# A change to a kernel

A Trainium2 kernel in raw Bass. Each change is traced through the code before it is run; then its result is given, and at the end why.

## The inputs

From the reference program:

~~~python
D_MODEL = 1024
BATCH = 1
SEQ = 256
DEPTH = 1
GRID_W = 64
CTX_LEN = 256
N_MIXERS = 4
N_MOD = 6
EPS = 1e-6
FFN_HIDDEN = -(-8 * D_MODEL // (3 * 256)) * 256
GLA_HEADS = 4
GLA_QK = D_MODEL // 2
GLA_VD = D_MODEL
GLA_DK = GLA_QK // GLA_HEADS
GLA_DV = GLA_VD // GLA_HEADS
GLA_RANK = 16
GLA_GATE_NORM = 16.0
GLA_CHUNK = 64
GLA_IN = 2 * GLA_QK + GLA_VD + D_MODEL + 2 * GLA_RANK
HY_SHORT = 3
HY_BANDS = 16
HY_EMB = 1 + 2 * HY_BANDS
HY_FILTER_DIM = 64
HY_DECAY_TARGET = 1e-2
HY_FAST_DECAY = 0.3
HY_SLOW_DECAY = 1.5
ML_HEADS = 4
ML_INNER = 2 * D_MODEL
ML_DH = ML_INNER // ML_HEADS
ML_BLOCK = 4
ML_NBLOCKS = ML_INNER // ML_BLOCK
ML_CONV = 3
ML_CHUNK = 64
S5_GROUP = 16
S5_GROUPS = D_MODEL // S5_GROUP
S5_STATE = 64
S5_DT_MIN = 1e-3
S5_DT_MAX = 1e-1
N_GLA = (DEPTH + 3) // N_MIXERS
N_HY = (DEPTH + 2) // N_MIXERS
N_ML = (DEPTH + 1) // N_MIXERS
N_S5 = DEPTH // N_MIXERS
CHUNK = 64
A_HEADS = 8
A_DK = 128
A_DV = 128
A_CONV = 4
A_W = A_HEADS * A_DV
B_HEADS = 16
def setup_inputs(seed=0):
    out = dict(first_inputs(seed))
    for name, value in second_inputs(seed + 1).items():
        if name != "x":
            out[name + "_2"] = value
    return out
def setup_inputs(seed=0):
    import zlib
    import numpy as np
    out = dict(_drawn_inputs(seed))
    spreads = {}
    factors = {'gla_norm_g': 5.529,
     'b_ada_2': 3.086,
     'b_gate_2': 8.0,
     'a_log_2': 5.908,
     'norm_a_2': 8.0,
     'rel_bias_2': 5.005,
     'ln1_b_2': 2.781,
     'b_conv_ffn_2': 7.932,
     'ln2_b_2': 2.849}
    for name, (base, spread) in spreads.items():
        noise = np.random.default_rng([zlib.crc32(name.encode()), seed]).standard_normal(out[name].shape)
        drawn = base * np.exp(spread * noise) if base else spread * noise
        out[name] = jnp.asarray(drawn.astype(out[name].dtype))
    for name, factor in factors.items():
        out[name] = (out[name] * factor).astype(out[name].dtype)
    return out
~~~

## The kernel

This version passes the check below. Parts that the changes do not touch are left out, as marked.

~~~python
from contextlib import ExitStack
import concourse.bass as bass
from concourse import mybir
import numpy as np
F32 = mybir.dt.float32
F32R = mybir.dt.float32r
I32 = mybir.dt.int32
ALU = mybir.AluOpType
ACT = mybir.ActivationFunctionType
AX_X = mybir.AxisListType.X
P = 128
D = 1024
KT = D // P
T = 256
# ... lines 15 to 20 left out
DH, DDK = 8, 128
BH, BDH = 16, 64
# ... lines 23 to 26 left out
RAW, PARTS, TURNS = 6, 4, 4
LAYERS = [("mod_first", "R", 8), ("gla_k", "SAA", 2), ("gla_v", "SAA", 4), ("gla_q", "S", 2),
          ("gla_r", "S", 4), ("gla_out", "SA", 4), ("ffn_in", "SA", 22),
          ("ffn_out", "SA", 2), ("ffn_out_rest", "S", 9), ("qkv", "S", 12), ("z", "S", 4),
          ("band_q", "S", 4), ("band_k", "S", 4), ("band_v", "S", 4), ("gates", "S", 8),
          ("branch_a", "S", 4), ("branch_b", "S", 4), ("mix", "S", 4), ("up", "S", 22),
          ("down", "S", 11)]
def plan_stream():
    stream, first, count_of = [], {}, {"S": 0, "R": 0, "A": 0}
    turn = 0
    for layer, pattern, count in LAYERS:
        first[layer] = (count_of["S"], turn)
        for _ in range(count):
            for kind in pattern:
# ... lines 41 to 47 stand in the diff
           ("ln2_g_2", 8), ("ln2_b_2", 8), ("conv_ffn_2", 132), ("b_conv_ffn_2", 44)]
COL, NCOL = {}, 0
for _name, _n in COLUMNS:
# ... lines 51 to 53 left out
N_SPLIT = sum(count * pattern.count("S") for _, pattern, count in LAYERS)
# ... lines 55 to 72 left out
    [("solve_copied", 9)],
]
FILL = {"q_sums": 4, "k_sums": 8, "gates_spread": 12, "betas_spread": 14, ("products", 0): 16, (0, 0): 20, (0, 5): 21,
# ... lines 76 to 81 stand in the diff
    with ExitStack() as ctx:
        def sb(name, shape, dt=F32, scope=ctx):
            return scope.enter_context(nc.sbuf_tensor(name, shape, dt))
        signals = {}
        def S(name):
            if name not in signals:
                signals[name] = ctx.enter_context(nc.semaphore(name))
            return signals[name]
        PB = ctx.enter_context(nc.psum_tensor("panel_banks", [P, TURNS, 512], F32))
# ... lines 91 to 119 left out
        def col(name, i=0, n=1):
            return cols[:, COL[name] + i:COL[name] + i + n]
        with ExitStack() as scope:
            hhi = sb("act_hi", [P, 16, T], F32R, scope)
            hlo = sb("act_lo", [P, 16, T], F32R, scope)
# ... lines 125 to 145 left out
        with ExitStack() as scope:
# ... lines 147 to 151 left out
            g_x = take(8, 2 * T)
# ... lines 153 to 156 left out
            g_e3 = take(8, 2 * T)
# ... lines 158 to 183 left out
        with ExitStack() as scope:
# ... lines 185 to 200 left out
            h3 = take(KT, T, at_=m_at + 10240)
# ... lines 202 to 208 left out
            od = take(DH, T, at_=m_at + 4096)
# ... lines 210 to 215 left out
            ga = take(16, T, at_=m_at + 14336)
            ya = take(KT, T, at_=m_at + 18432)
            yb = take(KT, T, at_=m_at + 20480)
            ob = take(KT, T, at_=m_at + 22528)
        block = ctx.enter_context(nc.Block())
        @block.sync
        def _(sp):
# ... lines 223 to 233 left out
        def _(pool):
            made = [0]
            def step(ins):
# ... lines 237 to 281 left out
        def _(pe):
            split = [0]
            turn = [0]
# ... lines 285 to 289 left out
            def take_turn():
                t = turn[0]
                turn[0] += 1
                if t >= TURNS:
                    pe.wait_ge(S("panel_evacuated"), t - TURNS + 1)
                return t % TURNS
# ... lines 296 to 301 left out
            def quarter(j, h, m, b, x_unit, nf=1, ready=None):
# ... lines 303 to 310 left out
                if m:
                    ins.then_inc(S("multiplied"), 1)
            def panel(j, x_unit, nf=1, ready=None):
                b = [take_turn() for _ in range(nf)]
                for h in range(2):
                    open_half(j, h)
                    for m in range(2):
                        quarter(j, h, m, b, x_unit, nf, ready)
# ... lines 319 to 326 left out
            def token_panel(j, x_unit, tiles):
                b = [take_turn() for _ in range(len(tiles) // 2)]
                for h in range(2):
# ... lines 330 to 332 left out
                    ins.then_inc(S("multiplied"), 1)
# ... lines 334 to 371 left out
            pair = lambda k: 2 * k
# ... lines 373 to 377 left out
            for i in range(8):
                if i >= 3:
                    pe.wait_ge(S("gate_biased"), i - 2)
# ... lines 381 to 390 left out
            pe.wait_ge(S("gate_biased"), 8)
# ... lines 392 to 409 left out
            pe.wait_ge(S("panel_evacuated"), 18)
# ... lines 411 to 449 left out
            def norm_part(name, count, r, src, bank=0, signal="norm_sum"):
                pe.wait_ge(S(name), count + r + 1)
# ... lines 452 to 456 left out
            single = lambda k: k
# ... lines 458 to 471 left out
            for i in range(22):
                panel(j, single, ready=None if i else "h2_lo")
# ... lines 474 to 486 stand in the diff
                                             start=(f == 0 and m % 2 == 0), stop=(f == FT - 1))
                        ins.then_inc(S("multiplied"), 1)
                    j += 1
                return j
            j = project_hidden(j, first["ffn_out"][1], "hidden_lo")
# ... lines 492 to 494 left out
            for i in range(12):
                panel(j, single, ready=None if i else "h3_lo")
# ... lines 497 to 516 left out
            def fill(step):
                while filled[0] < FILL.get(step, 0):
                    q = filled[0]
                    if q % 4 == 0:
# ... lines 521 to 527 stand in the diff
                        if q % 2:
                            ins.then_inc(S("multiplied"), 1)
                    filled[0] += 1
            for i in range(4):
                if i == 3:
                    qk_norm(0)
                panel(j, single)
                j += 1
            fill("q_sums")
# ... lines 537 to 562 left out
            for t in range(2):
# ... lines 564 to 574 left out
                for p, (name, lhs, rhs) in enumerate(steps):
                    for sem, count in SOLVE_WAITS[p]:
                        pe.wait_ge(S(sem), count + t * SOLVE_COUNTS[sem])
                    bank = 2 * (p % 2)
# ... lines 579 to 631 left out
                    ins.then_inc(S("state_step"), 1)
            j += 12
            pe.wait_ge(S("delta_squares"), 4)
# ... lines 635 to 640 stand in the diff
                r = slice(BDH * (h % 2), BDH * (h % 2) + BDH)
                if h >= 2:
                    pe.wait_ge(S("band_shifted"), 2 * (h - 1))
                pe.matmul(MB[:, h % 2, 0:P], bq[r, h // 2, 0:P], bk[r, h // 2, 0:P], start=True, stop=True)
                pe.matmul(MB[:, h % 2, P:384], bq[r, h // 2, P:T], bk[r, h // 2, :], start=True, stop=True)\
                    .then_inc(S("band_scores"), 1)
            def band_values(h):
                pe.wait_ge(S("band_probs"), h + 1)
                if h >= 2:
                    pe.wait_ge(S("probs_turned"), h - 1)
                for n in range(3):
# ... lines 652 to 661 stand in the diff
                          skip_group_check=True).then_inc(S("band_out"), 1)
            band_scores(0)
            band_scores(1)
            for h in range(BH):
                band_values(h)
# ... lines 667 to 677 stand in the diff
                panel(j, upper)
                j += 1
            pe.wait_ge(S("ob_lo"), 1)
            for _ in range(4):
                panel(j, single)
                j += 1
            for i in range(4):
                panel(j, upper, ready=None if i else "merged_lo")
# ... lines 686 to 701 left out
        def _(act):
            def exp_table():
                act.preload_act_table_set("natural_log_exp_and_others")
# ... lines 705 to 713 left out
            def then(ins):
                steps[0] += 1
                ins.then_inc(S("act_step"), 1)
                act.wait_ge(S("act_step"), steps[0])
            def upper_half(v):
                while done[0] <= min(v, 2 * N_SPLIT - 1):
# ... lines 720 to 722 left out
                    if v_ >= PARTS:
                        act.wait_ge(S("multiplied"), v_ - PARTS + 1)
# ... lines 725 to 727 left out
            def upper_parts(j):
                upper_half(2 * j + 1)
            def product(j):
                upper_half(2 * j + 4)
                act.wait_ge(S("multiplied"), 2 * j + 2)
            def factor(out_, sums, n, which, name):
                then(act.activation(out_, sums, ACT.Ln, scale=1.0 / n, bias=eps[:, which:which + 1]))
                act.activation(out_, out_, ACT.Exp, scale=-0.5).then_inc(S(name), 1)
# ... lines 736 to 740 left out
            exp_table()
# ... lines 742 to 746 left out
            for a in range(N_ROWS):
                if a == TURNS:
                    act.wait_ge(S("norm_sum"), 1)
# ... lines 750 to 755 stand in the diff
                    .then_inc(S("h1_hi"), 1)
            for k in range(KT):
                for s in range(2):
                    act.wait_ge(S("h1_scaled"), 2 * k + s + 1)
                    o = h1[:, k, s * T:s * T + T]
                    ins = act.activation(o, o, ACT.Identity, bias=modc[:, k, s:s + 1])
# ... lines 762 to 768 left out
            for i in range(2):
                product(j)
                for m in range(2):
                    act.activation(g_k[:, 2 * i + m, :], PB[:, (2 * j + m) % TURNS, :], ACT.Copy)\
                        .then_inc(S("panel_evacuated"), 1)
                upper_parts(j + 2)
                j += 1
            for i in range(4):
                product(j)
                for m in range(2):
                    act.activation(g_v[:, 2 * m:2 * m + 2, i * GDV:i * GDV + GDV],
                                   PB[:, (2 * j + m) % TURNS, :].rearrange("p (a b) -> p a b", a=2), ACT.Copy)\
# ... lines 781 to 793 stand in the diff
                nonlocal turn
                turn += 1
                return PB[:, (turn - 1) % TURNS, :]
            def pair(b):
                return b.rearrange("p (a b) -> p a b", a=2)
            for i in range(2):
                product(j)
                act.activation(g_q[:, 2 * i:2 * i + 2, :], pair(bank()), ACT.Copy).then_inc(S("panel_evacuated"), 1)
                upper_parts(j + 2)
                j += 1
            act.wait_ge(S("cumulated"), 1)
            act.activation(g_e1, g_x[:, :, 0:T], ACT.Exp, scale=1 / 16).then_inc(S("gate_exp"), 1)
            act.activation(g_e2, g_x[:, :, 0:T], ACT.Exp, scale=-1 / 16).then_inc(S("gate_exp"), 1)
            upper_parts(j + 2)
            act.wait_ge(S("end_diff"), 1)
            act.activation(g_e3, g_e3, ACT.Exp, scale=1 / 16).then_inc(S("gate_exp"), 1)
            for i in range(4):
                product(j)
                act.activation(g_r[:, 2 * i:2 * i + 2, :], pair(bank()), ACT.Silu).then_inc(S("panel_evacuated"), 1)
# ... lines 813 to 815 left out
            for n in range(8):
                t, half = (2, 3, 0, 1)[n // 2], n % 2
                act.wait_ge(S("keys_transposed"), n + 1)
                act.activation(g_kt[:, t, half * 4:half * 4 + 4, :].rearrange("p a b -> p (a b)"),
                               MB[:, n % 4, :], ACT.Copy).then_inc(S("keys_turned"), 1)
# ... lines 821 to 828 left out
            def upper_tiles(name, src, done_name, base=0, ready=0, bias=None):
                for k in range(KT):
# ... lines 831 to 833 left out
                    else:
                        ins = act.activation(hhi[:, base + k, :], src(k), ACT.Identity, bias=bias(k))
                    ins.then_inc(S(done_name), 1)
            upper_tiles("gla_gated", lambda k: g_o[:, k // 2, k % 2, :], "gla_hi")
            def evacuate_scaled(b, r, scale):
                act.activation(sq2[:, 2 * r:2 * r + 2, :], pair(b), ACT.Square).then_inc(S("squares"), 1)
                for m in range(2):
                    f = 2 * r + m
                    ins = act.activation(y1[:, f, :], b[:, m * T:m * T + T], ACT.Identity, scale=scale[:, f:f + 1])
# ... lines 843 to 851 stand in the diff
            act.wait_ge(S("accumulated"), 32)
            act.dma_start(cwide[:], bass.AP(c_rows.tensor, D, [[0, P], [1, D]])).then_inc(S("c_landed"), 16)
            act.wait_ge(S("norm_sum"), 2)
            factor(rs[:, 0:T], MB[:, 0, 0:T], D, 0, "norm_factor")
            for r in range(4):
# ... lines 857 to 862 stand in the diff
            widen_c(2)
            def hidden_upper(i, name):
                act.wait_ge(S(name), i + 1)
                act.activation(fhi[:, i, :], f_g[:, i % 2, :], ACT.Copy).then_inc(S("panel_evacuated"), 1)
            for i in range(22):
                product(j)
                act.activation(f_s[:, i % 2, :], bank()[:, 0:T], ACT.Silu).then_inc(S("hidden_silu"), 1)
                upper_parts(j + 2)
# ... lines 871 to 878 left out
            act.wait_ge(S("multiplied"), 2 * j)
            banks = [bank() for _ in range(4)]
            for r in range(4):
                act.activation(sq2[:, 2 * r:2 * r + 2, :], pair(banks[r]), ACT.Square).then_inc(S("squares"), 1)
            act.wait_ge(S("gains_ready"), 2)
            for r in range(4):
                for m in range(2):
                    f = 2 * r + m
                    ins = act.activation(y1[:, f, :], banks[r][:, m * T:m * T + T], ACT.Identity,
                                         scale=gcol[:, f:f + 1])
                ins.then_inc(S("panel_evacuated"), 1)
# ... lines 890 to 893 left out
            act.activation(hm[:, 0, :], MB[0:DH, 0, 0:T], ACT.Sigmoid).then_inc(S("rows_act"), 1)
# ... lines 895 to 899 left out
            act.activation(hrow[:, 0:1], hrow[:, 0:1], ACT.Exp).then_inc(S("rows_act"), 1)
            act.wait_ge(S("rows_ready"), 2)
            act.activation(hm[:, 3, :], hm[:, 5, :], ACT.Exp).then_inc(S("rows_act"), 1)
            for i in range(12):
                product(j)
                b = bank()
                for m in range(2):
                    ins = act.activation(cy[:, i % 2, m, :], b[:, m * T:m * T + T], ACT.Identity,
                                         scale=col("conv_a_2", 72 + 2 * i + m))
# ... lines 909 to 911 left out
                act.activation(qkv[:, 2 * i:2 * i + 2, :], cy[:, i % 2, :, :], ACT.Silu)\
                    .then_inc(S("panel_evacuated"), 1)
                j += 1
            for i in range(4):
                product(j)
                act.activation(zs[:, 2 * i:2 * i + 2, :], pair(bank()), ACT.Silu).then_inc(S("panel_evacuated"), 1)
                upper_parts(j + 2)
                if i < 2:
                    act.wait_ge(S("panel_evacuated"), first["z"][1])
                    act.activation(sq3[:, 8 * i:8 * i + 8, :], qkv[:, 8 * i:8 * i + 8, :], ACT.Square)\
                        .then_inc(S("qk_squares"), 1)
                j += 1
            tended = [0]
            def tend(step):
# ... lines 926 to 932 stand in the diff
                        dst = dst[:, :, i % 4 * 256:i % 4 * 256 + 256] if i >= 8 else dst[:, i % 4 * 2:i % 4 * 2 + 2, :]
                        act.activation(dst, pair(bank()), ACT.Copy, scale=BDH ** -0.5 if i < 4 else 1.0)\
                            .then_inc(S("panel_evacuated"), 1)
                    tended[0] += 1
            exp_table()
            all_banks = MB[:].rearrange("p a b -> p (a b)")
            act.wait_ge(S("qk_sums"), 1)
            factor(rs2, all_banks, 1, 0, "qk_factor")
            tend("q_sums")
# ... lines 942 to 944 left out
            tend("k_sums")
            act.wait_ge(S("rows_spread"), 1)
            act.activation(flat(eg), all_banks, ACT.Exp).then_inc(S("eg_ready"), 1)
            act.wait_ge(S("decay_diff"), 1)
            act.activation(dm, dm, ACT.Exp).then_inc(S("decay_exp"), 1)
# ... lines 950 to 961 left out
            for c in range(NCH):
                rows = slice(CHUNK * (c % 2), CHUNK * (c % 2) + CHUNK)
                cs = slice(c * CHUNK, c * CHUNK + CHUNK)
                tend(("begun", c))
                tend(("predicted", c))
                act.wait_ge(S("corrected"), c + 1)
                act.activation(vn[rows, :], flat(MB[rows, 2:4, :]), ACT.Copy).then_inc(S("v_new"), 1)
                tend(("corrected", c))
                act.wait_ge(S("delta_out"), c + 1)
# ... lines 971 to 979 stand in the diff
            src = bass.AP(rel_bias.tensor, 0, [[1, 64], [REL, BH], [1, T - 64]])
            act.dma_start(bx[0:64, :, 64:T], src).then_inc(S("bias_landed"), 16)
            def band_exp(h):
                act.wait_ge(S("band_negmax"), h + 1)
                for n, (a, b) in enumerate(((0, P), (P, 384))):
                    act.activation(bp[:, h % 2, a:b], bp[:, h % 2, a:b], ACT.Exp, bias=bst[:, h % 2, 2 + n:3 + n],
                                   accum_out=bst[:, h % 2, 4 + n:5 + n]).then_inc(S("band_exp"), 1)
            band_exp(0)
            for h in range(BH):
                if h + 1 < BH:
                    band_exp(h + 1)
                act.wait_ge(S("probs_transposed"), h + 1)
# ... lines 992 to 1011 stand in the diff
                act.wait_ge(S("merged"), i + 1)
                act.activation(hhi[:, 8 + 2 * i:10 + 2 * i, :], ya[:, 2 * i:2 * i + 2, :], ACT.Copy)\
                    .then_inc(S("merged_hi"), 1)
            for dst in (ya, yb):
                for i in range(4):
# ... lines 1017 to 1026 stand in the diff
                for m in range(2):
                    f = 2 * i + m
                    ins = act.activation(y3[:, f, :], b[:, m * T:m * T + T], ACT.Identity,
                                         scale=mod2[:, 16 + f:17 + f])
                ins.then_inc(S("panel_evacuated"), 1)
                upper_parts(j + 2)
                j += 1
            def layer_norm(count, name, dst, done_name):
                act.wait_ge(S("ln_sum"), count)
                act.activation(rs[:, 0:T], MB[:, 0, 0:T], ACT.Copy, scale=1.0 / D).then_inc(S("ln_mean"), 1)
                for r in range(4):
                    act.wait_ge(S("ln_centred"), 4 * count + r - 3)
                    act.activation(sq2[:, 2 * r:2 * r + 2, :], y3[:, 2 * r:2 * r + 2, :], ACT.Square)\
                        .then_inc(S("ln_squares"), 1)
                act.wait_ge(S("ln_var"), count)
                factor(rs[:, T:2 * T], MB[:, 1, 0:T], D, 1, "ln_factor")
                for k in range(KT):
                    act.wait_ge(S("ln_scaled"), 8 * (count - 1) + k + 1)
# ... lines 1045 to 1048 left out
            def h4_upper(k):
                act.wait_ge(S("h4_ready"), k + 1)
                act.activation(hhi[:, k, :], h2[:, k, :], ACT.Copy).then_inc(S("h4_hi"), 1)
# ... lines 1052 to 1054 left out
            for i in range(22):
                product(j)
                b = bank()
                for m in range(2):
                    ins = act.activation(f_u[:, i % 2, m, :], b[:, m * T:m * T + T], ACT.Identity,
                                         scale=col("conv_ffn_2", 88 + 22 * m + i),
                                         bias=col("b_conv_ffn_2", 22 * m + i))
# ... lines 1062 to 1073 left out
            act.wait_ge(S("multiplied"), 2 * j)
            for r in range(4):
                b = bank()
                for m in range(2):
                    f = 2 * r + m
                    ins = act.activation(y3[:, f, :], b[:, m * T:m * T + T], ACT.Identity,
                                         scale=mod2[:, 40 + f:41 + f])
                ins.then_inc(S("panel_evacuated"), 1)
            layer_norm(2, "ln2_b_2", f_out, "out_ready")
        @block.vector
        def _(dve):
            done = [0]
            steps = [0]
            def then(ins):
                steps[0] += 1
                ins.then_inc(S("dve_step"), 1)
                dve.wait_ge(S("dve_step"), steps[0])
            def lower_half(v):
                while done[0] <= min(v, 2 * N_SPLIT - 1):
                    v_, (j, h) = done[0], divmod(done[0], 2)
                    u = 2 * place[("S", j)] + h
                    dve.wait_ge(S("upper_ready"), v_ + 1)
                    dve.tensor_tensor(wlo[:, v_ % PARTS, :], raw[:, u % RAW, :],
                                      whi[:, v_ % PARTS, :].bitcast(F32), ALU.subtract)\
                        .then_inc(S("parts_ready"), 1)
                    done[0] += 1
            def lower_parts(j):
                lower_half(2 * j + 1)
            def flat(v):
                return v.rearrange("p a b -> p (a b)")
            def lower(dst, full, upper, name):
                dve.tensor_tensor(dst, full, upper.bitcast(F32), ALU.subtract).then_inc(S(name), 1)
# ... lines 1106 to 1110 left out
            def accumulate(count=1):
                for _ in range(count):
# ... lines 1113 to 1116 left out
                    for h in range(2):
                        u = 2 * place[("A", n)] + h
                        dst = modc[:, 16 + 2 * n + h, 0:1] if n < 16 else mod2[:, 2 * n - 32 + h:2 * n - 31 + h]
                        dve.wait_ge(S(f"landed{u % RAW}"), 16 * (u // RAW + 1))
                        dve.tensor_tensor_reduce(raw[:, u % RAW, :], raw[:, u % RAW, :], cwide[:], 1.0, 0.0,
                                                 ALU.mult, ALU.add, dst).then_inc(S("accumulated"), 1)
# ... lines 1123 to 1128 stand in the diff
            for s in range(2):
                ins = dve.scalar_tensor_tensor(sc_a[:, s, :], modc[:, 8:16, s], 1.0, col("norm_g", 0, 8),
                                               ALU.add, ALU.mult)
            then(ins)
            dve.wait_ge(S("norm_factor"), 1)
            def h1_lower(k):
                dve.wait_ge(S("h1_hi"), k + 1)
                lower(flat(hlo[:, 2 * k:2 * k + 2, :]), h1[:, k, :], flat(hhi[:, 2 * k:2 * k + 2, :]), "h1_lo")
            for k in range(KT):
                for s in range(2):
                    dve.scalar_tensor_tensor(h1[:, k, s * T:s * T + T], (xt[:], xc)[s][:, k, :],
                                             sc_a[:, s, k:k + 1], rs[:, s * T:s * T + T], ALU.mult, ALU.mult)\
                        .then_inc(S("h1_scaled"), 1)
                if k >= 2:
# ... lines 1143 to 1149 stand in the diff
            lower_parts(1)
            for i in range(8):
                dve.wait_ge(S("gate_sum"), i + 1)
                dve.tensor_scalar(g_x[:, i, :], MB[:, i % 3, :], col("gla_b_gate", i), None, ALU.add)\
                    .then_inc(S("gate_biased"), 1)
            for j in range(2, 7):
                accumulate(2)
                lower_parts(j)
            for i in range(8):
                if i % 4 == 0:
                    dve.wait_ge(S("gate_soft"), i // 4 + 1)
                    x4, e4 = g_x[:, i:i + 4, :], g_e3[:, i:i + 4, :]
# ... lines 1162 to 1181 left out
            dve.wait_ge(S("panel_evacuated"), first["gla_r"][1])
# ... lines 1183 to 1220 left out
            for h in range(GH):
                dve.wait_ge(S("gla_squares"), h + 1)
                for v in range(2):
                    ins = dve.scalar_tensor_tensor(g_o[:, h, v, :], PB[:, h, v * T:v * T + T],
                                                   col("gla_norm_g", v), g_r[:, 2 * h + v, :], ALU.mult, ALU.mult)
                ins.then_inc(S("gla_read"), 1)
# ... lines 1227 to 1232 stand in the diff
                hi, lo = hhi[:, base + k, :].bitcast(F32), hlo[:, base + k, :]
                if bias is None:
                    ins = dve.tensor_tensor(lo, src, hi, ALU.subtract)
                else:
                    ins = dve.scalar_tensor_tensor(lo, src, bias, hi, ALU.add, ALU.subtract)
                ins.then_inc(S(name + "_lo"), 1)
            def staggered(make, split, behind=2, n=KT):
                for k in range(n + behind):
                    if k < n:
                        make(k)
                    if k >= behind:
                        split(k - behind)
            g_ot = lambda k: g_o[:, k // 2, k % 2, :]
            staggered(lambda k: dve.tensor_tensor(g_ot(k), g_ot(k), g_rs[:, k // 2, :], ALU.mult)
# ... lines 1247 to 1256 stand in the diff
            def add_normed(r):
                dve.wait_ge(S("dve_step"), steps[0])
                dve.tensor_tensor(group(xt, r), group(xt, r), group(y1, r), ALU.add).then_inc(S("x_new"), 1)
            def normed(count, r):
                if r == 0:
                    dve.wait_ge(S("norm_factor"), count)
# ... lines 1263 to 1265 left out
            then(dve.scalar_tensor_tensor(sc_a[:, 0, :], modc[:, 32:40, 0], 1.0, col("norm_g", 16, 8),
                                          ALU.add, ALU.mult))
            dve.wait_ge(S("panel_evacuated"), 22)
# ... lines 1269 to 1274 stand in the diff
                                                         rs[:, 0:T], ALU.mult, ALU.mult)
                      .then_inc(S("h2_scaled"), 1),
                      lambda k: lower_tile(k, h2[:, k, :], "h2", bias=modc[:, 24 + k, 0:1]))
            def hidden_lower(i, evacuated, name):
                dve.wait_ge(S("panel_evacuated"), evacuated + i + 1)
                lower(flo[:, i, :], f_g[:, i % 2, :], fhi[:, i, :], name)
            t0 = first["ffn_in"][1]
# ... lines 1282 to 1295 left out
            for i in range(11):
# ... lines 1297 to 1300 left out
                if i == 1:
                    dve.wait_ge(S("accumulated"), 80)
                    then(dve.tensor_tensor(modc[:, 40:48, 0], modc[:, 40:48, 0], col("mod_b", 40, 8), ALU.add))
                    dve.tensor_tensor(gcol[:], modc[:, 40:48, 0], col("norm_g", 24, 8), ALU.mult)\
                        .then_inc(S("gains_ready"), 1)
                    then(dve.tensor_tensor(mod2[:], mod2[:], col("b_ada_2", 0, 48), ALU.add))
                    then(dve.tensor_scalar(sc_a[:, 1, :], mod2[:, 8:16], 1.0, None, ALU.add))
            dve.wait_ge(S("panel_evacuated"), first["qkv"][1])
            def make_h3(k):
                if k % 2 == 0:
                    normed(4, k // 2)
                    add_normed(k // 2)
# ... lines 1313 to 1319 stand in the diff
            dve.wait_ge(S("rows_act"), 2)
            then(dve.scalar_tensor_tensor(hm[:, 6, :], hm[:, 1, :], 0.0, hm[:, 4, :], ALU.max, ALU.add))
            then(dve.tensor_scalar(hm[:, 1, :], hm[:, 6, :], hrow[:, 0:1], -1.0, ALU.mult, ALU.mult))
# ... lines 1323 to 1326 left out
            then(ins)
# ... lines 1328 to 1333 left out
            for i in range(12):
# ... lines 1335 to 1337 left out
                for s in range(1, 4):
                    for m in range(2):
                        o = cy[:, i % 2, m, s:T]
                        ins = dve.scalar_tensor_tensor(o, b[:, m * T:m * T + T - s],
                                                       col("conv_a_2", 24 * (3 - s) + 2 * i + m), o,
                                                       ALU.mult, ALU.add)
                    if s < 3:
                        then(ins)
                ins.then_inc(S("conv_done"), 1)
                lower_parts(j + 2)
                j += 1
            for i in range(4):
                lower_parts(j + 2)
                j += 1
            tended = [0]
            def tend(step):
                while 2 * tended[0] + 2 <= FILL.get(step, 0):
                    lower_half(2 * j + tended[0] + PARTS)
                    tended[0] += 1
            dve.wait_ge(S("qk_factor"), 1)
            dve.scalar_tensor_tensor(flat(qkv[:, 0:8, :]), flat(qkv[:, 0:8, :]), DDK ** -0.5, rs2,
                                     ALU.mult, ALU.mult).then_inc(S("qk_normed"), 1)
            tend("q_sums")
            dve.wait_ge(S("qk_factor"), 2)
            kc = qkv[:, 8:16, :]
            dve.tensor_tensor(flat(kc), flat(kc), rs2, ALU.mult).then_inc(S("qk_normed"), 1)
            tend("k_sums")
# ... lines 1365 to 1418 left out
            for c in range(NCH):
# ... lines 1420 to 1430 left out
                if c < NCH - 1:
                    if c:
                        dve.wait_ge(S("delta_out"), c + 1)
                        then(dve.tensor_tensor(st, st, over_tokens(gl_end[:, :, c], P), ALU.mult))
                    dve.wait_ge(S("state_step"), c + 1)
                    if c:
                        ins = dve.tensor_tensor(flat(st), flat(st), flat(MB[:, 0:2, :]), ALU.add)
                    else:
                        ins = dve.tensor_copy(flat(st), flat(MB[:, 0:2, :]))
                    ins.then_inc(S("delta_state"), 1)
                dve.wait_ge(S("panel_evacuated"), first["band_v"][1] + 2 * c + 2)
# ... lines 1442 to 1453 stand in the diff
                dve.wait_ge(S("band_scores"), h + 1)
                if h >= 2:
# ... lines 1456 to 1464 left out
            for h in range(BH):
                if h + 1 < BH:
                    band_shift(h + 1)
                dve.wait_ge(S("band_exp"), 2 * h + 2)
                then(dve.reciprocal(bst[:, h % 2, 6:8], bst[:, h % 2, 4:6]))
                for n, (a, b) in enumerate(((0, P), (P, 384))):
# ... lines 1471 to 1482 stand in the diff
                dve.wait_ge(S("panel_evacuated"), first["branch_b"][1] + i + 1)
                then(dve.tensor_tensor(group(yb, i), group(yb, i), ga[:, 8 + 2 * i:10 + 2 * i, :], ALU.mult))
                dve.tensor_tensor(group(ya, i), group(ya, i), group(yb, i), ALU.add).then_inc(S("merged"), 1)
            def residual(turn, r):
# ... lines 1487 to 1504 stand in the diff
                j += 1
            def layer_norm(count, gain, after=None):
                dve.wait_ge(S("ln_in"), 4 * count)
                dve.wait_ge(S("ln_mean"), count)
                for r in range(4):
                    dve.tensor_tensor(group(y3, r), group(y3, r), over_tiles(rs[:, 0:T], 2), ALU.subtract)\
                        .then_inc(S("ln_centred"), 1)
                dve.wait_ge(S("ln_centred"), 4 * count)
                dve.wait_ge(S("ln_factor"), count)
# ... lines 1514 to 1598 left out
def kernel(**inputs):
# ... lines 1600 to 1604 left out
    for name in _ARGS:
        v = laid[name]
        arrays[f"in_{name}"] = v
        args.append(nc.dram_tensor(f"in_{name}", v.shape, mybir.dt.from_np(v.dtype), kind="ExternalInput").ap())
    args.append(nc.dram_tensor("out_x", (P, KT, T), F32, kind="ExternalOutput").ap())
# ... lines 1610 to 1612 left out
~~~

## The check

Each version is built for the chip and then run in the instruction-level simulator with its race detector on. The run must end, and the outputs must be finite and agree with the reference within bounds. A version can fail by a data race, a semaphore race, a deadlock, NaN or inf, wrong values, a read of memory that it has not written, or a refusal by the build. The simulator fills memory that was never written with NaN and refuses most reads of bytes that still belong to an earlier tile.

## Change 1, to the kernel above

~~~diff
--- before.py
+++ after.py
@@ -41,7 +41,7 @@
                 stream.append((kind, count_of[kind]))
                 count_of[kind] += 1
         turn += {"gla_k": 2 * count, "gla_v": 2 * count, "mod_first": 0, "ffn_out": 4, "ffn_out_rest": 0, "band_v": 2 * count,
-                 "down": 4}.get(layer, count)
+                 "down": 4, "gates": count + BH // 4}.get(layer, count)
     return stream, first
 COLUMNS = [("c", 8), ("c_ctx", 8), ("mod_b", 48), ("norm_g", 32), ("gla_b_gate", 8), ("gla_norm_g", 2),
            ("b_ada_2", 48), ("b_gate_2", 16), ("conv_a_2", 96), ("norm_a_2", 1), ("ln1_g_2", 8), ("ln1_b_2", 8),
@@ -76,6 +76,9 @@
         (0, 8): 22, (0, 11): 23, ("products", 1): 25, (1, 0): 29, (1, 5): 30, (1, 8): 31, (1, 11): 32}
 for _c in range(NCH):
     FILL.update({("begun", _c): 33 + 4 * _c, ("predicted", _c): 34 + 4 * _c, ("corrected", _c): 36 + 4 * _c})
+FILL["delta_norm"] = 52
+FILL.update({("head", _h): 54 + 2 * _h for _h in range(12)})
+FILL["heads_done"] = 80
 def two_blocks(nc, panels, x, ctx_x, columns, c_rows, w_glr, w_gate, w_beta_a, head_rows, rel_bias, out):
     stream, first = plan_stream()
     place = {entry: n for n, entry in enumerate(stream)}
@@ -474,13 +477,15 @@
                 j += 1
             def project_hidden(j, first_turn, name):
                 turn[0] = first_turn
-                banks = [take_turn() for _ in range(4)]
+                banks = []
                 for i in range(11):
                     for h in range(2):
                         f = 2 * i + h
                         open_half(j, h)
                         pe.wait_ge(S(name), f + 1)
                         for m in range(KT):
+                            if f == 0 and m % 2 == 0:
+                                banks.append(take_turn())
                             ins = three_pass(PB[:, banks[m // 2], (m % 2) * T:(m % 2) * T + T],
                                              tuple(w[:, m * P:m * P + P] for w in parts_of(j, 4 * h)),
                                              (fhi[:, f, :], flo[:, f, :]),
@@ -521,7 +526,7 @@
                         held[:] = [take_turn()]
                     if q % 2 == 0:
                         open_half(j + q // 4, q // 2 % 2)
-                    if q < 32:
+                    if not 32 <= q < 48:
                         quarter(j + q // 4, q // 2 % 2, q % 2, held, single)
                     else:
                         ins = token_quarter(j + q // 4, q // 2 % 2, q % 2, held[0], single, (0, q % 2 * P))
@@ -635,6 +640,8 @@
             for b in range(4):
                 ins = pe.matmul(MB[:, b, :], ones[:, 0:P], odq[:, 2 * b:2 * b + 2, :], start=True, stop=True)
             ins.then_inc(S("delta_norm_sum"), 1)
+            j -= 12
+            fill("delta_norm")
             pe.wait_ge(S("delta_factor"), 1)
             pe.wait_ge(S("panel_evacuated"), first["gates"][1])
             def band_scores(h):
@@ -652,10 +659,13 @@
                     ins = pe.transpose(MB[:, 2 + h % 2, (0, P, 256)[n]:(0, P, 256)[n] + P],
                                        bp[:, h % 2, n * P:n * P + P], ident[:])
                 ins.then_inc(S("probs_transposed"), 1)
+            out_bank = []
             def band_out(h):
                 pe.wait_ge(S("probs_turned"), h + 1)
                 r = slice(BDH * (h % 2), BDH * (h % 2) + BDH)
-                o = PB[r, h // 4, (h // 2 % 2) * T:(h // 2 % 2) * T + T]
+                if h % 4 == 0:
+                    out_bank[:] = [take_turn()]
+                o = PB[r, out_bank[0], (h // 2 % 2) * T:(h // 2 % 2) * T + T]
                 vcols = slice(h * BDH, h * BDH + BDH)
                 pe.matmul(o[:, P:T], bv[:, 1, vcols], bpt[:, h % 2, 256:384], start=True, stop=True)
                 pe.matmul(o, bv[:, 0, vcols], bpt[:, h % 2, 0:T], start=False, stop=True,
@@ -667,11 +677,9 @@
                 if h + 2 < BH:
                     band_scores(h + 2)
                 band_out(h)
-            turn[0] = first["gates"][1]
-            pe.wait_ge(S("band_read"), 1)
-            for _ in range(8):
-                panel(j, single)
-                j += 1
+                fill(("head", h))
+            fill("heads_done")
+            j += 20
             pe.wait_ge(S("oa_lo"), 1)
             upper = lambda k: 8 + k
             for _ in range(4):
@@ -750,6 +758,7 @@
                     factor(rs[:], MB[:, 0, :], D, 0, "norm_factor")
                 act.wait_ge(S("row_product"), 2 * a + 2)
                 act.activation(mod_rows[:, a, :], PB[0:2, a % TURNS, 0:256], ACT.Copy).then_inc(S("rows_read"), 1)
+            upper_parts(0)
             def h1_upper(k):
                 act.wait_ge(S("h1_ready"), k + 1)
                 act.activation(hhi[:, 2 * k:2 * k + 2, :].rearrange("p a b -> p (a b)"), h1[:, k, :], ACT.Copy)\
@@ -781,13 +790,15 @@
                         .then_inc(S("panel_evacuated"), 1)
                 upper_parts(j + 2)
                 j += 1
+                x4, e4 = (v[:, i // 2 * 4:i // 2 * 4 + 4, :] for v in (g_x, g_e3))
+                if i == 0:
+                    act.wait_ge(S("gate_biased"), 8)
+                    exp_table()
+                if i % 2 == 0:
+                    then(act.activation(e4, x4, ACT.Abs))
+                if i in (1, 2):
+                    then(act.activation(e4, e4, ACT.Exp, scale=-1.0))
                 if i % 2:
-                    g4, e4 = (v[:, 2 * i - 2:2 * i + 2, :] for v in (g_x, g_e3))
-                    act.wait_ge(S("gate_biased"), 2 * i + 2)
-                    if i == 1:
-                        exp_table()
-                    then(act.activation(e4, g4, ACT.Abs))
-                    then(act.activation(e4, e4, ACT.Exp, scale=-1.0))
                     act.activation(e4, e4, ACT.Ln, bias=eps[:, 2:3]).then_inc(S("gate_soft"), 1)
             turn = first["gla_q"][1]
             def bank():
@@ -843,9 +854,12 @@
                 ins.then_inc(S("panel_evacuated"), 1)
             act.wait_ge(S("gains_ready"), 1)
             for i in range(4):
-                product(j)
+                if i < 2:
+                    product(j)
+                act.wait_ge(S("multiplied"), 2 * j + 2)
                 evacuate_scaled(bank(), i, gcol)
-                upper_parts(j + 2)
+                if i < 3:
+                    upper_parts(j + 2)
                 j += 1
             def flat(v):
                 return v.rearrange("p a b -> p (a b)")
@@ -857,6 +871,7 @@
                 act.wait_ge(S("x_new"), r + 1)
                 act.activation(sq2[:, 2 * r:2 * r + 2, :], xt[:, 2 * r:2 * r + 2, :], ACT.Square)\
                     .then_inc(S("squares"), 1)
+            upper_parts(j + 1)
             act.wait_ge(S("norm_sum"), 3)
             factor(rs[:, 0:T], MB[:, 0, 0:T], D, 0, "norm_factor")
             upper_tiles("h2_scaled", lambda k: h2[:, k, :], "h2_hi", bias=lambda k: modc[:, 24 + k, 0:1])
@@ -926,7 +941,7 @@
                 while 2 * tended[0] + 2 <= FILL.get(step, 0):
                     g = tended[0]
                     upper_half(2 * j + g + PARTS)
-                    if g % 2:
+                    if g % 2 and g < 24:
                         i = g // 2
                         act.wait_ge(S("multiplied"), 2 * j + g + 1)
                         dst = (bq, bk, bv)[i // 4]
@@ -971,9 +986,16 @@
                 b = bank().rearrange("p (a b) -> p a b", a=DH)
                 act.activation(odq[:, :, cs], b, ACT.Square).then_inc(S("delta_squares"), 1)
                 act.activation(od[:, :, cs], b, ACT.Copy).then_inc(S("panel_evacuated"), 1)
-            j += 12
             act.wait_ge(S("delta_norm_sum"), 1)
             factor(rs2, all_banks, DDK, 0, "delta_factor")
+            tend("delta_norm")
+            def evacuate_gates(i):
+                act.wait_ge(S("multiplied"), 2 * (j + 12 + i) + 2)
+                b = bank()
+                for m in range(2):
+                    ins = act.activation(ga[:, 2 * i + m, :], b[:, m * T:m * T + T], ACT.Identity,
+                                         bias=col("b_gate_2", 2 * i + m))
+                ins.then_inc(S("panel_evacuated"), 1)
             act.wait_ge(S("band_masked"), 1)
             src = bass.AP(rel_bias.tensor, 0, [[1, 64], [REL, BH], [1, T]])
             act.dma_start(bx[64:128, :, :], src).then_inc(S("bias_landed"), 16)
@@ -992,20 +1014,24 @@
                 if h >= 2:
                     act.wait_ge(S("band_out"), h - 1)
                 act.activation(bpt[:, h % 2, :], MB[:, 2 + h % 2, 0:384], ACT.Copy).then_inc(S("probs_turned"), 1)
-            act.wait_ge(S("band_out"), BH)
-            act.activation(flat(ob), PB[:].rearrange("p a b -> p (a b)"), ACT.Copy).then_inc(S("band_read"), 1)
-            for i in range(8):
-                if i == 1:
-                    act.wait_ge(S("delta_gated"), 1)
-                    act.activation(flat(hhi[:, 8:16, :]), flat(od), ACT.Copy).then_inc(S("oa_hi"), 1)
-                product(j)
-                b = bank()
-                for m in range(2):
-                    ins = act.activation(ga[:, 2 * i + m, :], b[:, m * T:m * T + T], ACT.Sigmoid,
-                                         bias=col("b_gate_2", 2 * i + m))
-                ins.then_inc(S("panel_evacuated"), 1)
-                upper_parts(j + 2)
-                j += 1
+                tend(("head", h))
+                if h % 4 == 3:
+                    g = h // 4
+                    if g == 0:
+                        evacuate_gates(0)
+                    act.wait_ge(S("band_out"), h + 1)
+                    act.activation(ob[:, 2 * g:2 * g + 2, :], pair(bank()), ACT.Copy).then_inc(S("panel_evacuated"), 1)
+                    if g < 3:
+                        evacuate_gates(2 * g + 1)
+                        evacuate_gates(2 * g + 2)
+            tend("heads_done")
+            act.wait_ge(S("band_scores"), BH)
+            act.wait_ge(S("delta_gated"), 1)
+            act.activation(flat(hhi[:, 8:16, :]), flat(od), ACT.Copy).then_inc(S("oa_hi"), 1)
+            act.wait_ge(S("multiplied"), 2 * j + 40)
+            evacuate_gates(7)
+            j += 20
+            act.activation(ga, ga, ACT.Sigmoid).then_inc(S("gates_open"), 1)
             exp_table()
             act.activation(flat(hhi[:, 0:8, :]), flat(ob), ACT.Copy).then_inc(S("ob_hi"), 1)
             def merged_upper(i):
@@ -1017,10 +1043,13 @@
                     product(j)
                     act.activation(dst[:, 2 * i:2 * i + 2, :], pair(bank()), ACT.Copy)\
                         .then_inc(S("panel_evacuated"), 1)
+                    if dst is yb and i == 3:
+                        merged_upper(2)
+                        merged_upper(3)
                     upper_parts(j + 2)
                     j += 1
-            for i in range(4):
-                merged_upper(i)
+                    if dst is yb and i in (1, 2):
+                        merged_upper(i - 1)
             for i in range(4):
                 product(j)
                 b = bank()
@@ -1123,6 +1152,7 @@
             dve.wait_ge(S("constants"), CONSTANTS)
             dve.wait_ge(S("columns_landed"), 16)
             dve.wait_ge(S("x_landed"), 32)
+            lower_parts(0)
             dve.wait_ge(S("rows_turned"), 1)
             then(dve.tensor_tensor(modc[:, 0:16, :], MB[:, 1, 0:32].rearrange("p (a b) -> p a b", b=2),
                                    over_tokens(col("mod_b", 0, 16), 2), ALU.add))
@@ -1143,7 +1173,6 @@
                     h1_lower(k - 2)
             h1_lower(6)
             h1_lower(7)
-            lower_parts(0)
             dve.wait_ge(S("glr_sum"), 1)
             dve.tensor_copy(glr, MB[0:32, 0, :]).then_inc(S("glr_ready"), 1)
             accumulate(2)
@@ -1227,6 +1256,7 @@
             dve.wait_ge(S("gla_read"), 4)
             dve.tensor_tensor(gcol[:], modc[:, 16:24, 0], col("norm_g", 8, 8), ALU.mult)\
                 .then_inc(S("gains_ready"), 1)
+            lower_parts(13)
             dve.wait_ge(S("gla_factor"), 1)
             def lower_tile(k, src, name, base=0, bias=None):
                 dve.wait_ge(S(name + "_hi"), k + 1)
@@ -1247,10 +1277,10 @@
                       .then_inc(S("gla_gated"), 1),
                       lambda k: lower_tile(k, g_ot(k), "gla"))
             j = 12
-            lower_parts(13)
             for i in range(4):
                 accumulate()
-                lower_parts(j + 2)
+                if i < 3:
+                    lower_parts(j + 2)
                 j += 1
             def group(v, r):
                 return v[:, 2 * r:2 * r + 2, :]
@@ -1269,6 +1299,7 @@
             for r in range(4):
                 normed(2, r)
                 add_normed(r)
+            lower_parts(j + 1)
             dve.wait_ge(S("x_new"), 4)
             dve.wait_ge(S("norm_factor"), 3)
             staggered(lambda k: dve.scalar_tensor_tensor(h2[:, k, :], xt[:, k, :], sc_a[:, 0, k:k + 1],
@@ -1313,7 +1344,7 @@
                     dve.wait_ge(S("x_new"), 5 + k // 2)
                 dve.tensor_scalar(h3[:, k, :], xt[:, k, :], sc_a[:, 1, k:k + 1], mod2[:, k:k + 1],
                                   ALU.mult, ALU.add).then_inc(S("h3_ready"), 1)
-            staggered(make_h3, lambda k: lower_tile(k, h3[:, k, :], "h3"))
+            staggered(make_h3, lambda k: lower_tile(k, h3[:, k, :], "h3"), behind=1)
             dve.wait_ge(S("rows_act"), 1)
             dve.tensor_scalar(hm[:, 1, :], MB[0:DH, 0, T:2 * T], hrow[:, 1:2], None, ALU.add)\
                 .then_inc(S("rows_ready"), 1)
@@ -1442,12 +1473,12 @@
                 oc = od[:, :, c * CHUNK:c * CHUNK + CHUNK]
                 dve.scalar_tensor_tensor(oc, oc, col("norm_a_2"), zs[:, :, c * CHUNK:c * CHUNK + CHUNK],
                                          ALU.mult, ALU.mult).then_inc(S("delta_scaled"), 1)
-            j += 12
             dve.wait_ge(S("delta_norm_sum"), 1)
             dve.memset(bx[0:64, :, 0:64], NEG).then_inc(S("band_masked"), 1)
             dve.wait_ge(S("delta_scaled"), 4)
             dve.wait_ge(S("delta_factor"), 1)
             dve.tensor_tensor(flat(od), flat(od), rs2, ALU.mult).then_inc(S("delta_gated"), 1)
+            tend("delta_norm")
             dve.wait_ge(S("delta_gated"), 1)
             dve.wait_ge(S("bias_landed"), 32)
             def band_shift(h):
@@ -1471,12 +1502,11 @@
                     ins = dve.tensor_scalar(bp[:, h % 2, a:b], bp[:, h % 2, a:b], bst[:, h % 2, 6 + n:7 + n],
                                             None, ALU.mult)
                 ins.then_inc(S("band_probs"), 1)
-            for i in range(8):
-                lower_parts(j + 2)
-                j += 1
-                if i == 1:
-                    dve.wait_ge(S("oa_hi"), 1)
-                    lower(flat(hlo[:, 8:16, :]), flat(od), flat(hhi[:, 8:16, :]), "oa_lo")
+                tend(("head", h))
+            tend("heads_done")
+            j += 20
+            dve.wait_ge(S("oa_hi"), 1)
+            lower(flat(hlo[:, 8:16, :]), flat(od), flat(hhi[:, 8:16, :]), "oa_lo")
             dve.wait_ge(S("ob_hi"), 1)
             lower(flat(hlo[:, 0:8, :]), flat(ob), flat(hhi[:, 0:8, :]), "ob_lo")
             def merge(i):
@@ -1487,18 +1517,24 @@
                 dve.wait_ge(S("panel_evacuated"), turn + r + 1)
                 dve.scalar_tensor_tensor(group(y3, r), group(xt, r), ALPHA, group(y3, r), ALU.mult, ALU.add)\
                     .then_inc(S("ln_in"), 1)
-            for i in range(8):
+            def merged_lower(i):
+                dve.wait_ge(S("merged_hi"), i + 1)
+                for k in (2 * i, 2 * i + 1):
+                    dve.tensor_tensor(hlo[:, 8 + k, :], ya[:, k, :], hhi[:, 8 + k, :].bitcast(F32), ALU.subtract)\
+                        .then_inc(S("merged_lo"), 1)
+            for i in range(4):
                 lower_parts(j + 2)
-                if i == 3:
-                    dve.wait_ge(S("panel_evacuated"), first["branch_b"][1])
-                    dve.tensor_tensor(ya, ya, ga[:, 0:8, :], ALU.mult)
-                j += 1
+                j += 1
+            dve.wait_ge(S("gates_open"), 1)
+            dve.wait_ge(S("panel_evacuated"), first["branch_b"][1])
+            then(dve.tensor_tensor(ya, ya, ga[:, 0:8, :], ALU.mult))
             for i in range(4):
+                lower_parts(j + 2)
+                j += 1
                 merge(i)
-            for k in range(KT):
-                dve.wait_ge(S("merged_hi"), k // 2 + 1)
-                dve.tensor_tensor(hlo[:, 8 + k, :], ya[:, k, :], hhi[:, 8 + k, :].bitcast(F32), ALU.subtract)\
-                    .then_inc(S("merged_lo"), 1)
+                if i:
+                    merged_lower(i - 1)
+            merged_lower(3)
             for i in range(4):
                 lower_parts(j + 2)
                 residual(first["mix"][1], i)
~~~

### Trace

1. Hunks in order.
 - `plan_stream`: "gates" takes 8 + 4 = 12 turns.
 - `FILL`: entries to 52, 54..76 and 80.
 - `project_hidden`: the four `take_turn()` calls move into the first row of matmuls.
 - PE `fill`: `quarter` is used for q ≥ 48.
 - PE band: `j -= 12`, `fill("delta_norm")`, `out_bank` by turn, `fill(("head", h))`; the gate panels and the `band_read` wait go.
 - ACT: `upper_parts(0)` earlier; `gate_soft` chain respaced; gla_out look-ahead shortened, `upper_parts(j + 1)` later; `g < 24`; `evacuate_gates` into `ga` with Identity, `ob` by pairs, one Sigmoid over `ga`, `gates_open`; `merged_upper` inside the yb loop.
 - DVE: `lower_parts` moved, `behind=1`, tends added, `oa_lo` moved, `merged_lower` interleaved with `merge`.

2. Turns. Let T0 = `first["gates"][1]`. Do PE and ACT agree on banks? PE: `delta_norm` runs q 48..51 on T0. `band_out(0)` takes T0+1; head 0 takes T0+2 (gate 1); head 2 T0+3 (gate 2); `band_out(4)` T0+4; head 4 T0+5; head 6 T0+6; `band_out(8)` T0+7; heads 8 and 10 T0+8 and T0+9; `band_out(12)` T0+10; `heads_done` T0+11. ACT at h=3 reads gate 0, ob 0, gates 1 and 2; at h=7 ob 1, gates 3, 4; at h=11 ob 2, gates 5, 6; at h=15 ob 3; last gate 7. The orders match, and 12 turns are counted.

3. Can `take_turn` stall the band loop? `band_out(4)` needs `panel_evacuated` T0+1, which ACT gives at h=3 after `band_out` ≥ 4 heads could be queued, all issued before `band_out(4)`. Head 4 needs T0+2 (ob 0, h=3); head 8 needs T0+5 (ob 1, h=7, after `band_out(7)`); T0+11 needs T0+8 (ob 2, h=11). Gates 1 and 2 finish at q=59, in head 3. No stall.

4. Split halves in the fills. For g=25 ACT runs `upper_half(2*j + 29)`, which needs `multiplied` ≥ 2j+26, reached at q=51 since `quarter` increments when m is 1. The last, g=39, reaches half 2j+43, so after `j += 20` the next is `upper_half(2*j + 4)`. ACT and DVE stay in step.

5. Early changes. `upper_parts(0)` touches halves 0 and 1, below PARTS, so it waits on no `multiplied`. `lower_parts(0)` waits only for those. For `gate_soft`: i=0 Abs of tiles 0:4, i=1 Exp and Ln, i=2 Abs and Exp of 4:8, i=3 Ln; each Abs and Exp is inside `then`. `gate_biased` ≥ 8 at i=0 comes from DVE before its `lower_parts(2)`, which the first value panel needs anyway. Closed.

6. gla_out, j=12..15. ACT i=2 waits `multiplied` 30 and prepares panel 16; half 33 needs `multiplied` 30. DVE's third `accumulate()` precedes `lower_parts(16)`. Panel 17 is prepared after `x_new`; its half 35 needs 32. `project_hidden` takes the same four turns, at m = 0, 2, 4, 6. `h3` with `behind=1` only waits sooner on `h3_hi`. Closed.

7. `ga` and `ob` are now written during the band phase, at `m_at+14336` and `m_at+22528`. Which band buffers lie there is in lines left out, so nothing is concluded from this.

8. The Sigmoid over the gates. ACT issues:
 `evacuate_gates(7)`, whose last write is `act.activation(ga[:, 2 * i + m, :], ..., ACT.Identity, ...)` followed by `ins.then_inc(S("panel_evacuated"), 1)`;
 `j += 20`;
 `act.activation(ga, ga, ACT.Sigmoid).then_inc(S("gates_open"), 1)`.
 What orders the read of `ga[:, 14:16, :]` behind its write? The increment exists, but ACT does not wait for it. The last wait, `act.wait_ge(S("multiplied"), 2 * j + 40)`, stands before `evacuate_gates(7)`. No other engine's wait lies between. For gates 5 and 6, the increments are T0+9 and T0+10, while the last PE turn waits only for T0+8, so `multiplied` does not carry them either.

9. Does the ACT queue order them itself? The Trainium skill's VectorE page says that, with no semaphore between two consecutive instructions, a same-engine read-after-write can be stale, and includes a ScalarE accumulator output used as the next operation's scale. Strict FIFO covers the start, not the landing of data. The kernel treats ACT that way: `then` follows each Abs and Ln, and `act.wait_ge(S("panel_evacuated"), first["z"][1])` precedes the Square that reads ACT's own `qkv`. Here there is neither, so this is an unordered write and read of SBUF.

10. `ob` likewise. The h=15 copy into `ob[:, 6:8, :]` increments `panel_evacuated` to T0+11. `act.activation(flat(hhi[:, 0:8, :]), flat(ob), ACT.Copy)` then reads it. Formerly PE waited on `band_read`, and ACT's later `multiplied` waits carried the order; that wait is gone, and PE's last turn asks for T0+8. The copy is farther from its writer, but still unordered.

11. `oa_hi`: it waits `delta_gated`; `band_out` ≥ 16 is already met, so bands are finished. `ob_hi` overwrites `hhi[:, 0:8]` only after `multiplied` 2j+40, when all gate panels have been read. Closed.

12. Merge interleaving, with B the first branch_b panel. DVE at i=3 runs `lower_parts(j + 2)` = `lower_half(2B+11)` and then `merge(3)`. It needs `upper_ready` ≥ 2B+12. ACT at yb, i=3, j=B+3: `product(j)` splits up to half 2B+10, so `upper_ready` stands at 2B+11. It then runs `merged_upper(2)` and `merged_upper(3)`, the latter waiting `merged` ≥ 4, and only afterwards `upper_parts(j + 2)`, which would make half 2B+11. DVE cannot reach `merge(3)` without that half; ACT cannot make it without `merge(3)`. A cycle on every schedule. For i=1 and 2 `merged_upper` follows `upper_parts`, so those pass.

13. Weighing. Two faults stand. The cycle of step 12 is certain, but it comes eight panels after the Sigmoid. The unordered access of steps 8 and 9 is executed earlier, with write and read adjacent on ACT, so the race detector should meet it before the run can stall. The forecast is a data race on `ga`; should the detector let ACT's own order stand, the hang at `merged_upper(3)` follows.

Verdict before the run: it fails with a data race (chance of passing: 3 in 100).

### Result

The version failed with a data race.

~~~text
RaceCondition: Single-core race (core 0)
READ(mix_work) without proper synchronization with prior op WRITE(mix_work) which is Activation instruction #534, but this READ is only synchronized with Activation instructions through #529.
Prior Instruction I-10157 : ACT Activation wait:S[multiplied]>=170 out=[dt.float32@mix_work_set+17920:[[25600, 128], [1, 256]]] in=[dt.float32@panel_banks_set+1536:[[2048, 128], [1, 256]], dt.float32@columns_set+168:[[475, 128], [1, 1]], 1, 0] func=ActivationFunctionType.Identity 
Current Instruction I-10159 : ACT Activation out=[dt.float32@mix_work_set+14336:[[25600, 128], [1, 4096]]] in=[dt.float32@mix_work_set+14336:[[25600, 128], [1, 4096]], 0, 1, 0] func=ActivationFunctionType.Sigmoid  update:S[gates_open]++1
~~~

## Trying a fix

Step 8 found it: write #534 (I-10157, `multiplied` 170, offset 17920) is tile 14 of `ga` at 14336; read I-10159 is the Sigmoid, synchronized only through #529. One `panel_evacuated` wait at `first["branch_a"][1]` also cures step 10; moving `merged_upper` cures step 12.

~~~diff
--- before.py
+++ after.py
@@ -1032,4 +1032,5 @@
             evacuate_gates(7)
             j += 20
+            act.wait_ge(S("panel_evacuated"), first["branch_a"][1])
             act.activation(ga, ga, ACT.Sigmoid).then_inc(S("gates_open"), 1)
             exp_table()
@@ -1044,11 +1045,9 @@
                     act.activation(dst[:, 2 * i:2 * i + 2, :], pair(bank()), ACT.Copy)\
                         .then_inc(S("panel_evacuated"), 1)
-                    if dst is yb and i == 3:
-                        merged_upper(2)
-                        merged_upper(3)
                     upper_parts(j + 2)
                     j += 1
-                    if dst is yb and i in (1, 2):
+                    if dst is yb and i:
                         merged_upper(i - 1)
+            merged_upper(3)
             for i in range(4):
                 product(j)
~~~

The 12 evacuations since `first["gates"][1]` bring the count exactly to the wait, covering every write of `ga` and `ob`; all come from ACT before it, so it cannot hang. With `upper_parts` first, DVE gets half 2B+11, reaches `merge(3)` and frees `merged_upper(3)`. Of `multiplied`, the added half needs only the count that `product` already awaited. Left-out buffer placement and faults in the layers after the merge remain the risk. Chance of passing: 85 in 100.

The patched version passed the check.

The run confirms the patched version as a whole; it was not run on a chip. The two hunks were tested together, so neither is proven alone, and no run showed step 12's cycle or step 10's `ob` race. The wait cures the race instead of quieting the detector. ACT now holds the Sigmoid for gate 7's evacuation, and `merged_upper(2)` and `merged_upper(3)` come after `upper_parts`; the change's interleaving otherwise stays.

## Why change 1 failed

An engine's read of its own earlier write needs a wait or an explicit drain that covers that write's completion. The message reports this read as not synchronized with that write, and step 9 takes its ground from the Trainium skill. Before the change the Sigmoid read PSUM directly, and nothing on ACT read `ga` again.

On a chip the harm is unclear: the skill's ScalarE case is an accumulator output used as a scale, and here the read reaches tile 14 only after 3584 elements. Not run.

The trace in hindsight. Step 8 decided it, with step 9 supplying the rule.

Step 8's closing remark is false: `multiplied` ≥ 2j+40 does carry gates 5 and 6. PE reaches it after `band_out(15)`, which waits `probs_turned` ≥ 16, and ACT issues that copy after both gates. Only gate 7 is left open. The last ACT wait is also not the one that step 8 quotes but the one inside `evacuate_gates(7)`, for the same count; it too stands before both writes, so the finding holds.

Step 9's "`then` follows each Abs and Ln" is too wide: the `gate_soft` Ln only increments `gate_soft`, and the steps inside `then` there are Abs and Exp.

Step 3 is false in "which ACT gives at h=3 after `band_out` ≥ 4": T0+1 comes from `evacuate_gates(0)`, issued before that wait. Its no-stall finding stands.

Step 12's cycle holds by the count.

Step 10's finding on `ob` holds by the count, though the message does not name it; the added wait covers it. Step 7 rested on left-out lines and concluded nothing.

To carry over. When an activation is split into an evacuation and a later in-place pass on the same engine, check that the engine itself waits for the last evacuation's increment, and that another engine's count really carries it if it does not.
